# A change to a kernel

A Trainium2 kernel in raw Bass for eight cores. Each change is traced through the code before it is run; then its result is given, and at the end why.

## The inputs

From the reference program:

~~~python
D_MODEL = 1024
BATCH = 16
SEQ = 2048
DEPTH = 1
D_FF = 2816
N_HEADS = 8
QK_NOPE_DIM = 64
QK_ROPE_DIM = 32
QK_HEAD_DIM = QK_NOPE_DIM + QK_ROPE_DIM
V_HEAD_DIM = 64
Q_LORA_RANK = 384
KV_LORA_RANK = 256
CONV_DIM = 1024
CONV_WIDTH = 3
ROPE_THETA = 10000.0
Q_BLOCK = 128
NORM_EPS = 1e-6
ATTN_OUT_DIM = N_HEADS * V_HEAD_DIM
N_BRANCHES = 2
IN_SIZES = (Q_LORA_RANK, KV_LORA_RANK, QK_ROPE_DIM, CONV_DIM, CONV_DIM, CONV_DIM, D_MODEL, D_MODEL)
IN_DIM = sum(IN_SIZES)
IN_SPLITS = tuple(int(s) for s in np.cumsum(IN_SIZES)[:-1])
kernel_name = "hybrid_mla_shortconv_macaron_block"
def setup_inputs(seed: int = 0) -> dict:
    key = jax.random.key(seed)
    ks = jax.random.split(key, 32)
    def w(k, shape, fan_in):
        return jax.random.normal(k, shape, jnp.float32) * fan_in ** -0.5
    def gain(k, n):
        return 1.0 + 0.02 * jax.random.normal(k, (n,), jnp.float32)
    positions = jnp.broadcast_to(jnp.arange(SEQ, dtype=jnp.int32)[None, :], (BATCH, SEQ))
    return {
        "x": jax.random.normal(ks[0], (BATCH, SEQ, D_MODEL), jnp.float32),
        "positions": positions,
        "ffn1_norm": gain(ks[1], D_MODEL),
        "ffn1_w_gate": w(ks[2], (D_MODEL, D_FF), D_MODEL),
        "ffn1_w_up": w(ks[3], (D_MODEL, D_FF), D_MODEL),
        "ffn1_w_down": w(ks[4], (D_FF, D_MODEL), D_FF),
        "mix_norm": gain(ks[5], D_MODEL),
        "w_in": w(ks[6], (D_MODEL, IN_DIM), D_MODEL),
        "gate_bias": 0.01 * jax.random.normal(ks[7], (N_BRANCHES * D_MODEL,), jnp.float32),
        "q_a_norm": gain(ks[8], Q_LORA_RANK),
        "w_uq": w(ks[9], (Q_LORA_RANK, N_HEADS * QK_HEAD_DIM), Q_LORA_RANK),
        "kv_a_norm": gain(ks[10], KV_LORA_RANK),
        "w_uk": w(ks[11], (KV_LORA_RANK, N_HEADS * QK_NOPE_DIM), KV_LORA_RANK),
        "w_uv": w(ks[12], (KV_LORA_RANK, N_HEADS * V_HEAD_DIM), KV_LORA_RANK),
        "q_head_norm": gain(ks[13], QK_HEAD_DIM),
        "k_head_norm": gain(ks[14], QK_HEAD_DIM),
        "w_proj_attn": w(ks[15], (ATTN_OUT_DIM, D_MODEL), ATTN_OUT_DIM),
        "conv_w": w(ks[16], (CONV_WIDTH, CONV_DIM), CONV_WIDTH),
        "w_proj_conv": w(ks[17], (CONV_DIM, D_MODEL), CONV_DIM),
        "w_out": w(ks[18], (D_MODEL, D_MODEL), D_MODEL),
        "ffn2_norm": gain(ks[19], D_MODEL),
        "ffn2_w_gate": w(ks[20], (D_MODEL, D_FF), D_MODEL),
        "ffn2_w_up": w(ks[21], (D_MODEL, D_FF), D_MODEL),
        "ffn2_w_down": w(ks[22], (D_FF, D_MODEL), D_FF),
    }
~~~

## The kernel

This version passes the check below. Parts that the changes do not touch are left out, as marked.

~~~python
import math
import numpy as np
import concourse.bass as bass
import concourse.mybir as mybir
from concourse.bass_utils import run_bass_kernel_spmd
F32 = mybir.dt.float32
BF16 = mybir.dt.bfloat16
I32 = mybir.dt.int32
AF = mybir.ActivationFunctionType
ALU = mybir.AluOpType
AX = mybir.AxisListType
NCORES = 8
S = 2048
D = 1024
DFF = 2816
NH = 8
# ... lines 17 to 19 left out
TOK = 4096
G = 512
TPG = G // 128
NG = TOK // G
GPS = S // G
NTILE = TOK // 128
NFC = DFF // 128
NPAIR = NFC // 2
UNIT = 1024
NU = TOK // UNIT
UT = UNIT // 128
# ... lines 31 to 94 left out
    for (n, F) in plan:
# ... lines 96 to 127 left out
CONV0 = 4
# ... lines 129 to 131 left out
GBLK = {"P1": (0, 0), "P2": (1, 1), "P6": (5, 2), "P7": (2, 4), "P5": (4, 3), "P4": (3, 6), "P3": (6, 5)}
DORD = ("P1", "P2", "P6", "P5", "P7", "P3", "P4")
DBLK = {"P1": 0, "P2": 1, "P6": 2, "P5": 3, "P7": 4, "P3": 5, "P4": 6}
DBANKS = {"A": (1, 6), "B": (5, 4), "C": (2, 0)}
DCHAIN = {"P1": "A", "P2": "B", "P6": "A", "P5": "C", "P7": "A", "P3": "C", "P4": "A"}
GP = 2 * NU * NPAIR
DP = 2 * NU * 4
# ... lines 139 to 145 stand in the diff
def ring_order(plan):
    off = {"xc": 1024, "gc": 0, "gb": 2048, "ga": 1536, "gt": 2560, "wa": 1024, "wc": 0}
    order, first = [], {}
    for s in plan:
        if s[0] not in DENSE or s[3] != 1 or s[0] == "po" and s[2] % TPG:
# ... lines 151 to 158 left out
def weave(*streams):
    items = []
    for k, st in enumerate(streams):
        total = sum(c for c, _ in st) or 1.0
        at = 0.0
        for n, (c, steps) in enumerate(st):
            items.append((at / total, k, n, steps))
            at += c
    items.sort(key=lambda x: x[:3])
    return [s for it in items for s in it[3]]
# ... lines 169 to 188 left out
def qkv_stream(g):
    t0 = g * TPG
    out = [(0.5, ([("CSL", g)] if g else []) + [("CS", g), ("F", t0)])]
    for tt in range(TPG):
        t = t0 + tt
        if tt + 1 < TPG:
            out.append((1.0, [("F", t + 1)]))
        out.append((1.0, [("MQ", t)]))
        out.append((1.0, [("MK", t)]))
        out.append((1.0, [("B", t)]))
    return out
def dense_tile(kind, g, c):
    return [(0.5, [(kind, g, c, 0)]), (0.5, [(kind, g, c, 1)])]
def conv_stream(g, c0, c1):
    out = []
    for c in range(c0, c1):
        for kind in ("xc", "gc", "gb"):
            out += dense_tile(kind, g, c)
    return out
# ... lines 208 to 220 left out
    return [("HT", g, tt) for tt in range(TPG)]
def load_h(g):
    return [(1.0, [s]) for s in load_steps(g)]
def ffn_unit(fu):
    first, last = fu % NU == 0, fu % NU == NU - 1
# ... lines 226 to 235 stand in the diff
                p.append(("M1", fu - 1, 3, 1))
# ... lines 237 to 283 stand in the diff
    for n in range(UT):
        p.append(("NA", n))
        p.append(("NB", n))
        if n:
            p.append(("NC", n - 1))
# ... lines 289 to 296 stand in the diff
            fill = proj_stream(g - 1) + conv_stream(g, 0, 1) + outp_stream(g - 1) + conv_stream(g, 1, 8)
        else:
            fill = conv_stream(g, CONVP if g else CONV0, 8)
        nxt = qkv_stream(g + 1) + [(2.0, [])] if gi < GPS - 1 else []
        side = []
        if gi and g + 2 < NG:
# ... lines 303 to 312 stand in the diff
            p += weave(proj_stream(g) + conv_stream(g + 1, 0, CONVP) + outp_stream(g), qkv_stream(g + 1) + [(1.0, [])],
                       [(16.0, [])] + load_h(g + 3))
    p += [("HB", NU, k) for k in range(UT)] + [("LD", NU, 0)]
    p += weave(proj_stream(NG - 1) + outp_stream(NG - 1), [(1.0, []), (1.0, [("TS", NU)])])
    for fu in range(NU, 2 * NU):
# ... lines 318 to 320 left out
def PE_COUNT(s):
# ... lines 322 to 325 left out
    return {"G1": 56, "DP": 77, "F": 16, "MQ": 6, "MK": 4, "S": 1, "AV": 1}.get(s[0], 0)
# ... lines 327 to 336 left out
class Queue:
    def __init__(self, e, sem):
        self.e = e
        self.sem = sem
        self.past = {}
    def wait_ge(self, name, val):
        if val > self.past.get(name, 0):
# ... lines 344 to 350 stand in the diff
    nc = bass.Bass("TRN2", target_bir_lowering=False, dynamic_dma_scratch_size=6144)
    woff = {}
    o = 0
    for n, F in weight_plan():
        woff[n] = (o, F)
        o += F
# ... lines 357 to 359 left out
    for n, F in mix_plan():
        moff[n] = (o, F)
        o += F
    MTOT = o
    x_d = nc.dram_tensor("x", [TOK, D], F32, kind="ExternalInput").ap()
    pos_d = nc.dram_tensor("pos", [128, NTILE], I32, kind="ExternalInput").ap()
# ... lines 366 to 369 left out
    out_d = nc.dram_tensor("out", [TOK, D], F32, kind="ExternalOutput").ap()
    x1_d = nc.dram_tensor("x1s", [TOK, D], F32).ap()
    x2_d = nc.dram_tensor("x2s", [TOK, D], F32).ap()
    xh_d = nc.dram_tensor("xhs", [TOK, D], BF16).ap()
    xf_d = nc.dram_tensor("xfs", [TOK, D], BF16).ap()
    cs_d = nc.dram_tensor("css", [128, 2, NTILE * 16], F32).ap()
    wm_d = nc.dram_tensor("wms", [128, MTOT], BF16).ap()
    names = list(SEMS)
    for pre, k in (("xin", UT), ("xr", 4), ("xs", 4), ("xo", 4), ("xq", 4), ("ring", NRING), ("slot", 4), ("wd", 3), ("xm", 2),
                   ("ht", 3), ("tl", 2), ("csr", 2)):
        names += [f"{pre}{i}" for i in range(k)]
    sem = {n: nc.alloc_semaphore(n) for n in names}
# ... lines 382 to 385 left out
    cur = [(nc.sbuf_base + 31) // 32 * 32]
    def mk(name, shape, dt):
        nb = (2 if dt == BF16 else 4) * math.prod(shape)
        t = nc.alloc_sbuf_tensor_at(name, [128] + list(shape), dt, offset=cur[0])
        cur[0] = (cur[0] + nb + 31) // 32 * 32
        assert cur[0] <= HI, (name, cur[0], HI)
        return t
# ... lines 393 to 400 left out
    lms = mk("lms", [2, 8], F32)
    lrl = mk("lrl", [2, 8], F32)
    lr2 = mk("lr2", [2, 8], F32)
# ... lines 404 to 407 left out
    krt = mk("krt", [64], F32)
    kro = mk("kro", [2, 32], F32)
    carry = mk("carry", [8, 2], F32)
    dscr = [mk(f"dscr{i}", [1032], F32) for i in range(2)]
    msq = mk("msq", [2, 8], F32)
    mrr = mk("mrr", [2, 8], F32)
    R0 = cur[0]
    def at(pos):
        cur[0] = R0 + pos
    KB = 1024
    A_HB, A_SLOT, A_ACT, A_WD, A_SROT, A_TMP, A_GM = 0, 28 * KB, 56 * KB, 100 * KB, 177 * KB, 188 * KB, 202 * KB
    assert R0 + 206 * KB <= HI, (R0, HI)
# ... lines 420 to 422 left out
    assert cur[0] == R0 + A_ACT
    act = mk("act", [4, NPAIR, 512], BF16)
    wdT = mk("wdT", [7, NPAIR, 512], BF16)
    assert cur[0] == R0 + A_SROT
    srot = [mk(f"srot{i}", [NPAIR, 128], BF16) for i in range(4)]
    tmp = [[mk(f"tmp{'gu'[x]}{k}", [512], F32) for x in range(2)] for k in range(3)]
    sg = mk("sg", [512], F32)
    assert cur[0] == R0 + A_GM
    growm = mk("growm", [D], F32)
    xr = []
    for i in (2, 3):
        at(A_SLOT + i * 7 * KB)
        xr.append(mk(f"xr{i}", [D], F32)[:])
    xr += [b[:, 0:D] for b in dscr]
    xm_lo = []
    for i in (2, 3):
        at(A_SLOT + i * 7 * KB + 4 * KB)
        xm_lo.append(mk(f"xm{i}", [D], BF16))
    xm_hi = []
    for i in (2, 3):
        at(A_ACT + (i * NPAIR + 9) * KB)
        xm_hi.append(mk(f"xmh{i}", [D], BF16))
    at(A_WD)
    xin0 = [mk(f"xin0_{i}", [D], F32) for i in range(UT)]
    xn0 = [mk(f"xn0_{i}", [D], BF16) for i in range(UT)]
# ... lines 448 to 461 stand in the diff
    CQ = mk("CQ", [TPG, 128], F32)
    glat = mk("glat", [640], F32)
# ... lines 464 to 477 stand in the diff
    at(A_ACT)
    KTg = [None] + [mk(f"KT{i}", [TPG, NH, 128], BF16) for i in range(1, GPS)]
    Vg = [None] + [mk(f"V{i}", [TPG, 4, 192], BF16) for i in range(1, GPS)]
    xo.append(mk("xo1", [G], F32))
    assert cur[0] <= R0 + A_WD
    at(A_WD)
    hT = [None, mk("hT1", [8, G], BF16), None]
    at(A_WD + 11 * KB)
# ... lines 486 to 492 left out
    assert cur[0] <= R0 + A_SROT
    at(A_WD + 8 * KB)
    xo.append(mk("xo2", [G], F32))
    assert cur[0] <= R0 + A_WD + 11 * KB
# ... lines 497 to 499 left out
    assert cur[0] <= R0 + A_TMP
# ... lines 501 to 504 left out
    at(A_TMP + 12 * KB)
    xo.append(mk("xo3", [G], F32))
    assert cur[0] <= R0 + A_GM
# ... lines 508 to 511 left out
        return banks[:, i, :]
    def KTt(st):
        return KTg[st // TPG][:, st % TPG]
    def Vt(st):
        return Vg[st // TPG][:, st % TPG]
# ... lines 517 to 525 stand in the diff
        return n // UT + 1
    def xm_of(j, h):
        return (xm_hi if j == 3 else xm_lo)[h]
    def xr_of(j, h):
        return xr[2 * (j % 2) + h]
# ... lines 531 to 553 left out
    T1 = T1b[:].rearrange("p (h d) -> p h d", h=NH)
    q2 = banks[:, QBANK:QBANK + 2, :].rearrange("p a (h d) -> p (a h) d", d=128)
    def tensor_program(e):
# ... lines 557 to 559 left out
        def dense_bank(kind, g, c, half):
            t = tile_no[kind, g, c]
            if half == 0 or kind == "wa":
                if t < 3:
                    q.wait_ge("ds", 7 * DP // 2)
# ... lines 565 to 568 left out
        for s in plan:
            kind = s[0]
            if kind == "NC":
                n = s[1]
                q.wait_ge("ident", 16)
                q.wait_ge("nxn", n + 1)
# ... lines 575 to 578 left out
            elif kind == "G1":
# ... lines 580 to 593 left out
                for name, x in PORD:
# ... lines 595 to 621 left out
                    wa, hb = GBLK[name]
# ... lines 623 to 625 left out
                    i.then_inc(sem["pp"], 1)
# ... lines 627 to 662 left out
                    i.then_inc(sem["dp"], 1)
# ... lines 664 to 680 left out
                i.then_inc(sem["la"], 1)
                for k in range(8):
                    i = e.matmul(bk(VBANK)[:, 0:320], lhsT=h[:, k, tsl], rhs=wlat[:, k, 384:704], start=k == 0, stop=k == 7)
                i.then_inc(sem["lb"], 1)
# ... lines 685 to 734 left out
            elif kind in DENSE:
# ... lines 736 to 738 left out
                if half == 0 or kind == "wa":
# ... lines 740 to 750 left out
                    elif kind == "po" and c == 0:
                        q.wait_ge("mrg", 8 * (g + 1))
                for k in range(4) if kind == "wa" else range(4 * half, 4 * half + 4):
                    last = k == (3 if kind == "wa" else 7)
# ... lines 755 to 762 left out
                    i = e.matmul(b, lhsT=l_, rhs=r_, start=k == 0, stop=last)
                if half:
                    i.then_inc(sem[kind], 1)
    def scalar_program(e):
        q = Queue(e, sem)
        def scratch(what, g, c):
            k = chunk_no[what, g, c]
            if k < 2:
                q.wait_ge(f"xs{2 + k}", 16 * NG)
                q.wait_ge("mxn", NTILE)
            else:
# ... lines 774 to 777 left out
                else:
                    q.wait_ge("mrg", 8 * pg + pc + 1)
            return dscr[k % 2]
        for s in plan:
            kind = s[0]
            if kind == "NA":
                n = s[1]
# ... lines 785 to 793 stand in the diff
                d = 4 * fu + j
                q.wait_ge("ds", 7 * d + 6 + h)
                q.wait_ge(f"xm{h}", 16 * d)
                e.activation(out=xm_of(j, h)[:], in_=xr_of(j, h), func=AF.Square, scale=1.0 / 32.0,
                             accum_out=msq[:, h, 0:1]).then_inc(sem["msq"], 1)
            elif kind == "RS":
                j = s[1]
                q.wait_ge("rope", 8 * (j + 1) - 1)
                e.activation(out=dscr[0][:, 0:512] if j else dscr[0][:, 512:1024], in_=dscr[1][:, 0:512], func=AF.Sin).then_inc(sem["rope"], 1)
            elif kind == "G1":
                _, fu, c = s
                m = NPAIR * fu + c
                if fu == NU and c == 0:
                    q.wait_ge("at", 4 * NG)
                for x in range(2):
                    q.wait_ge("pp", pp(m, "P1", x))
                    q.wait_ge("mp", 2 * (m - 1) + 1)
                    e.activation(out=tmp[0][x][:], in_=gbank(c, "P1", x), func=AF.Copy).then_inc(sem["cp"], 1)
                q.wait_ge("pp", pp(m, "P6", 0))
                q.wait_ge("md", 2 * m)
                e.activation(out=tmp[1][0][:], in_=gbank(c, "P6", 0), func=AF.Copy).then_inc(sem["cp"], 1)
                q.wait_ge("ad", 6 * m + 1)
                e.activation(out=tmp[0][0][:], in_=tmp[0][0][:], func=AF.Silu).then_inc(sem["si"], 1)
                q.wait_ge("pp", pp(m, "P6", 1))
                e.activation(out=tmp[1][1][:], in_=gbank(c, "P6", 1), func=AF.Copy).then_inc(sem["cp"], 1)
            elif kind == "G2":
                _, fu, c = s
                m = NPAIR * fu + c
                for x in range(2):
                    q.wait_ge("pp", pp(m, "P7", x))
                    q.wait_ge("mp", 2 * m)
                    e.activation(out=tmp[2][x][:], in_=gbank(c, "P7", x), func=AF.Copy).then_inc(sem["cp"], 1)
                q.wait_ge("ad", 6 * m + 3)
                e.activation(out=tmp[2][0][:], in_=tmp[2][0][:], func=AF.Silu).then_inc(sem["si"], 1)
                q.wait_ge("pp", pp(m, "P4", 0))
                if fu == NU and c == 0:
                    q.wait_ge("xq3", 16 * 2 * NG)
                e.activation(out=sg[:], in_=gbank(c, "P4", 0), func=AF.Silu).then_inc(sem["si"], 1)
            elif kind == "G3":
                _, fu, c = s
                m = NPAIR * fu + c
                q.wait_ge("ad", 6 * m + 5)
                e.activation(out=tmp[1][0][:], in_=tmp[1][0][:], func=AF.Silu).then_inc(sem["si"], 1)
            elif kind == "F":
                t = s[1]
                b = t % 2
                q.wait_ge("q5a", t + 1)
                q.wait_ge("lms", t - 1)
                q.wait_ge("lsq", 3 * t)
                e.activation(out=junk[:, 0:384], in_=bk(QBANK)[:, 0:384], func=AF.Square, scale=isq,
                             accum_out=lac[:, b, 0:1]).then_inc(sem["lsq"], 1)
                q.wait_ge("krt", t + 1)
                e.activation(out=junk[:, 384:640], in_=bk(VBANK)[:, 0:256], func=AF.Square, scale=isk,
                             accum_out=lac[:, b, 1:2]).then_inc(sem["lsq"], 1)
                e.activation(out=junk[:, 640:672], in_=bk(VBANK)[:, 256:288], func=AF.Square, scale=ish,
                             accum_out=lac[:, b, 2:3]).then_inc(sem["lsq"], 1)
# ... lines 850 to 854 left out
            elif kind == "MK":
# ... lines 856 to 859 left out
                e.activation(out=SQk, in_=bk(QBANK).rearrange("p (h d) -> p h d", h=NH), func=AF.Square,
                             scale=ish).then_inc(sem["sqk"], 1)
# ... lines 862 to 893 left out
    def vector_program(e):
        q = Queue(e, sem)
        def slot_sums(q, e, fu, c, x):
            r0 = 4 * (2 * (NPAIR * fu + c) + x)
            w = slots[(2 * c + x) % 4]
            q.wait_ge(f"slot{(2 * c + x) % 4}", slot_no(fu, c))
            if c == 1 and fu:
                q.wait_ge(f"xm{x}", 16 * (4 * min(fu, NU) - 1))
            e.tensor_tensor(out=w[:, 4], in0=w[:, 2], in1=w[:, 3], op=ALU.add).then_inc(sem["ss"], 1)
            q.wait_ge("ss", r0 + 1)
            e.tensor_tensor(out=w[:, 5], in0=w[:, 4], in1=w[:, 0], op=ALU.subtract).then_inc(sem["ss"], 1)
            e.tensor_tensor(out=w[:, 2], in0=w[:, 0], in1=w[:, 2], op=ALU.subtract).then_inc(sem["ss"], 1)
            q.wait_ge("ss", r0 + 2)
            e.tensor_tensor(out=w[:, 6], in0=w[:, 1], in1=w[:, 5], op=ALU.subtract).then_inc(sem["ss"], 1)
        def token_sum(q, e, fu, k):
            if fu == 0:
                q.wait_ge("hc", UT)
            else:
                q.wait_ge("hb", 16 * UT * fu)
                q.wait_ge("pp", 14 * NPAIR * fu)
            q.wait_ge("ts", 4 * fu + (0, 1, 0, 2)[k])
            o, a, b = ((12, 16, 0), (8, 20, 12), (16, 20, 16), (24, 4, 8))[k]
            e.tensor_tensor(out=hB[:, o:o + 4], in0=hB[:, a:a + 4], in1=hB[:, b:b + 4], op=ALU.subtract).then_inc(sem["ts"], 1)
        def down_sum(q, e, fu, j, k):
            d = 4 * fu + j
            a = act[:, :, :, j * 128:(j + 1) * 128]
            s1, s2, s4 = (srot[(3 * j + n) % 4][:] for n in range(3))
            if k == 0:
                e.tensor_tensor(out=s1, in0=a[:, 2], in1=a[:, 3], op=ALU.add).then_inc(sem["dsm"], 1)
            elif k == 1:
                q.wait_ge("dsm", 4 * d + 1)
                if j:
                    q.wait_ge("dp", 7 * (d - 1) + 4)
                e.tensor_tensor(out=s2, in0=s1, in1=a[:, 0], op=ALU.subtract).then_inc(sem["dsm"], 1)
            elif k == 2:
                q.wait_ge("dsm", 4 * d + 1)
                e.tensor_tensor(out=a[:, 2], in0=a[:, 0], in1=a[:, 2], op=ALU.subtract).then_inc(sem["dsm"], 1)
            else:
                q.wait_ge("dsm", 4 * d + 2)
                if j:
                    q.wait_ge("dp", 7 * (d - 1) + 3)
                e.tensor_tensor(out=s4, in0=a[:, 1], in1=s2, op=ALU.subtract).then_inc(sem["dsm"], 1)
        def mix_norm(q, e, fu, j, h):
# ... lines 937 to 939 left out
            e.scalar_tensor_tensor(out=xm_of(j, h)[:], in0=xr_of(j, h), scalar=mrr[:, h, 0:1], in1=growm[:],
                                   op0=ALU.mult, op1=ALU.mult).then_inc(sem["mxn"], 1)
        for s in plan:
            kind = s[0]
            if kind == "NB":
                n = s[1]
# ... lines 946 to 951 stand in the diff
                n = s[1]
                q.wait_ge("ptr", n + 1)
                tv = bk(n).bitcast(BF16).rearrange("p (a b) -> p a b", a=8)
                p0 = 16 * (n // 4)
                e.tensor_copy(out=hB[:, p0:p0 + 8, (n % 4) * 128:(n % 4 + 1) * 128], in_=tv).then_inc(sem["hc"], 1)
            elif kind == "TS":
                for k in range(4):
                    token_sum(q, e, s[1], k)
                for x in range(2):
                    slot_sums(q, e, s[1], 0, x)
            elif kind == "M2":
                _, fu, j, h = s
                mix_norm(q, e, fu, j, h)
            elif kind == "WT":
                _, fu, k = s
                k0 = 4 * (NPAIR * (fu // NU) + k)
                q.wait_ge(f"wd{k % 3}", wd_no(fu, k))
                w = wdT[:, :, k, :]
                e.tensor_tensor(out=w[:, 3], in0=w[:, 4], in1=w[:, 0], op=ALU.subtract).then_inc(sem["wt"], 1)
                q.wait_ge("wt", k0 + 1)
                e.tensor_tensor(out=w[:, 2], in0=w[:, 5], in1=w[:, 3], op=ALU.subtract).then_inc(sem["wt"], 1)
                e.tensor_tensor(out=w[:, 4], in0=w[:, 5], in1=w[:, 4], op=ALU.subtract).then_inc(sem["wt"], 1)
                q.wait_ge("wt", k0 + 2)
                e.tensor_tensor(out=w[:, 6], in0=w[:, 1], in1=w[:, 2], op=ALU.subtract).then_inc(sem["wt"], 1)
            elif kind == "G1":
                _, fu, c = s
                m = NPAIR * fu + c
                for x in range(2):
                    t = tmp[0][x][:]
                    q.wait_ge("pp", pp(m, "P2", x))
                    q.wait_ge("cp", 6 * m + 1 + x)
                    e.tensor_tensor(out=t, in0=t, in1=gbank(c, "P2", x), op=ALU.add).then_inc(sem["ad"], 1)
            elif kind == "G2":
                _, fu, c = s
                m = NPAIR * fu + c
                for x in range(2):
                    t = tmp[2][x][:]
                    q.wait_ge("pp", pp(m, "P5", x))
                    q.wait_ge("cp", 6 * m + 5 + x)
                    e.tensor_tensor(out=t, in0=t, in1=gbank(c, "P5", x), op=ALU.add).then_inc(sem["ad"], 1)
                    if x == 0 and c + 1 < NPAIR:
                        slot_sums(q, e, fu, c + 1, 0)
            elif kind == "G3":
                _, fu, c = s
                m = NPAIR * fu + c
                t = tmp[1][0][:]
                q.wait_ge("pp", pp(m, "P3", 0))
                q.wait_ge("cp", 6 * m + 3)
                e.tensor_tensor(out=t, in0=t, in1=gbank(c, "P3", 0), op=ALU.add).then_inc(sem["ad"], 1)
                q.wait_ge("pp", pp(m, "P4", 1))
                q.wait_ge("si", 4 * m + 3)
                if fu and c == 0:
                    q.wait_ge("dp", 28 * fu)
                if c == 9:
                    for h in range(2):
                        q.wait_ge(f"xm{h}", 16 * 4 * min(fu, NU))
                e.tensor_tensor(out=act[:, 1, c, :], in0=sg[:], in1=gbank(c, "P4", 1), op=ALU.mult).then_inc(sem["md"], 1)
                t = tmp[1][1][:]
                q.wait_ge("pp", pp(m, "P3", 1))
                q.wait_ge("cp", 6 * m + 4)
                e.tensor_tensor(out=t, in0=t, in1=gbank(c, "P3", 1), op=ALU.add).then_inc(sem["ad"], 1)
                q.wait_ge("ad", 6 * m + 6)
                q.wait_ge("si", 4 * m + 4)
                e.tensor_tensor(out=act[:, 2, c, :], in0=tmp[1][0][:], in1=t, op=ALU.mult).then_inc(sem["md"], 1)
                if c + 1 < NPAIR:
                    slot_sums(q, e, fu, c + 1, 1)
# ... lines 1018 to 1027 stand in the diff
                d = 4 * fu + j
                x1, x2 = xr_of(j, 0), xr_of(j, 1)
                for n, name in enumerate(DORD):
                    x = x2 if name in ("P5", "P7", "P4") else x1
                    hf = slice(0, 512) if name in ("P1", "P2", "P4") else slice(512, 1024)
# ... lines 1033 to 1038 left out
                    if name in ("P2", "P7"):
                        q.wait_ge("ds", 7 * d + n)
                    elif name == "P3":
                        q.wait_ge("ds", 7 * d + 3)
                    q.wait_ge("dp", 7 * d + n + 1)
                    e.scalar_tensor_tensor(out=x[:, hf], in0=bk(DBANKS[DCHAIN[name]][j % 2]), scalar=0.5, in1=x[:, hf],
                                           op0=ALU.mult, op1=ALU.add).then_inc(sem["ds"], 1)
                    if j < 3 and 3 <= n < 6:
# ... lines 1047 to 1057 stand in the diff
                _, j, part = s
                r0 = 8 * j
                posi = dscr[1][:, 512:512 + NTILE].bitcast(I32)
                posf = dscr[1][:, 544:544 + NTILE]
                tA, tB = dscr[0][:, 0:512], dscr[1][:, 0:512]
                tC, tK = dscr[0][:, 512:1024], dscr[1][:, 512:1024]
# ... lines 1064 to 1066 left out
                if j == 0 and part == 0:
# ... lines 1068 to 1071 left out
                    e.tensor_tensor(out=tA.rearrange("p (t f) -> p t f", f=16),
                                    in0=posf[:, :, None].broadcast_to([128, NTILE, 16]),
                                    in1=par[:, None, P_INVF:P_INVF + 16].broadcast_to([128, NTILE, 16]),
# ... lines 1075 to 1080 left out
                if part == 0:
                    e.tensor_scalar(out=tB, in0=tA, scalar1=0.0 if j else 0.5 * math.pi, scalar2=None, op0=ALU.add).then_inc(sem["rope"], 1)
                    q.wait_ge("rope", r0 + 1)
                    e.tensor_scalar(out=tC.bitcast(I32), in0=tB, scalar1=1.0 / TWO_PI, scalar2=None, op0=ALU.mult).then_inc(sem["rope"], 1)
                    q.wait_ge("rope", r0 + 2)
                    e.tensor_copy(out=tK, in_=tC.bitcast(I32)).then_inc(sem["rope"], 1)
                else:
                    q.wait_ge("rope", r0 + 3)
                    e.scalar_tensor_tensor(out=tB, in0=tK, scalar=-C1, in1=tB, op0=ALU.mult, op1=ALU.add).then_inc(sem["rope"], 1)
                    q.wait_ge("rope", r0 + 4)
                    e.scalar_tensor_tensor(out=tB, in0=tK, scalar=-C2, in1=tB, op0=ALU.mult, op1=ALU.add).then_inc(sem["rope"], 1)
                    q.wait_ge("rope", r0 + 5)
# ... lines 1093 to 1099 left out
            elif kind == "WLAT":
                q.wait_ge("setd", 5)
                q.wait_ge("pp", 14 * GP // 2)
                e.tensor_copy(out=CQ[:, :, 0:64], in_=gqn[:, None, :].broadcast_to([128, TPG, 64])).then_inc(sem["setd"], 1)
            elif kind == "CS":
# ... lines 1105 to 1107 left out
                for dst, base in ((CQ[:, :, 64:128], P_GQR), (ckr[:, g % 2], P_GKR)):
                    for j in range(2):
                        e.tensor_tensor(
                            out=dst[:, :, 32 * j:32 * j + 32].rearrange("p t (a f) -> p t a f", a=2),
                            in0=cs[g % 2][:, j, :].rearrange("p (t f) -> p t f", f=16)[:, :, None, :].broadcast_to([128, TPG, 2, 16]),
                            in1=par[:, None, base + 32 * j:base + 32 * j + 32].rearrange("p t (a f) -> p t a f", a=2).broadcast_to([128, TPG, 2, 16]),
                            op=ALU.mult).then_inc(sem["ck"], 1)
            elif kind == "F":
# ... lines 1116 to 1125 stand in the diff
                e.tensor_tensor(out=qk5[b][:, 0:384], in0=bk(QBANK)[:, 0:384], in1=glat[:, 0:384], op=ALU.mult).then_inc(sem["q5a"], 1)
                q.wait_ge("lb", t + 1)
                e.tensor_tensor(out=qk5[b][:, 384:640], in0=bk(VBANK)[:, 0:256], in1=glat[:, 384:640], op=ALU.mult).then_inc(sem["q5b"], 1)
                q.wait_ge("ck", 4 * (g + 1))
                q.wait_ge("kro", t)
                e.tensor_tensor(out=krt[:], in0=bk(VBANK)[:, 256:320], in1=ckr[:, g % 2, tt, :], op=ALU.mult).then_inc(sem["krt"], 1)
            elif kind == "MQ":
# ... lines 1133 to 1136 left out
                e.tensor_tensor(out=T1, in0=q2, in1=CQ[:, t % TPG, None, :].broadcast_to([128, NH, 128]), op=ALU.mult).then_inc(sem["t1"], 1)
# ... lines 1138 to 1160 left out
            elif kind == "gc" and s[3]:
                _, g, c, _ = s
                sx = dscr[chunk_no["conv", g, c] % 2]
# ... lines 1164 to 1205 left out
    def gpsimd_program(e):
        q = Queue(e, sem)
        pieces = mix_plan()
        for s in plan:
# ... lines 1210 to 1214 left out
            elif kind == "NA":
# ... lines 1216 to 1221 left out
                q.wait_ge("nxn", n - 1)
                e.tensor_tensor(out=rr[:, b, 0:1], in0=ssq[:, b, 1:2], in1=nhalf[:, 0:1], op=ALU.pow).then_inc(sem["nrr"], 1)
            elif kind == "M1":
# ... lines 1225 to 1229 left out
                q.wait_ge("mxn", n - 1)
                e.tensor_tensor(out=mrr[:, b, 0:1], in0=msq[:, b, 1:2], in1=nhalf[:, 0:1], op=ALU.pow).then_inc(sem["mrr"], 1)
            elif kind == "LD":
                _, fu, c = s
                m = NPAIR * fu + c
                off = woff[f"f{fu // NU + 1}w{c}"][0]
                for x in range(2):
                    sl = (2 * c + x) % 4
                    if c >= 2:
# ... lines 1239 to 1245 stand in the diff
                    elif fu and c == 0:
                        q.wait_ge("pp", 14 * NPAIR * fu)
                    elif fu:
                        q.wait_ge(f"xs{x}", 16 * 2 * fu)
                        if fu < NU:
                            q.wait_ge("mxn", 8 * (fu - 1) + 5 + x)
                    e.dma_start(out=slots[sl][:, 0:4, :].rearrange("p a n -> p (a n)"),
                                in_=ws_d[:, off + 2048 * x:off + 2048 * x + 2048]).then_inc(sem[f"slot{sl}"], 16)
            elif kind == "WD":
                _, fu, k = s
                off = woff[f"f{fu // NU + 1}d{k}"][0]
                if k == 0:
                    if fu == 0:
                        q.wait_ge("hc", UT)
                    else:
                        q.wait_ge("po", 8 * NG)
                        for i in range(4):
                            q.wait_ge(f"xq{i}", 16 * 2 * NG)
                if k >= 3:
                    q.wait_ge("wt", 4 * (NPAIR * (fu // NU) + k - 2))
# ... lines 1266 to 1268 left out
            elif kind == "G1":
                _, fu, c = s
                m = NPAIR * fu + c
                q.wait_ge("si", 4 * m + 1)
                q.wait_ge("ad", 6 * m + 2)
                if fu and c == 0:
                    q.wait_ge("dp", 28 * fu)
                e.tensor_tensor(out=act[:, 0, c, :], in0=tmp[0][0][:], in1=tmp[0][1][:], op=ALU.mult).then_inc(sem["mp"], 1)
            elif kind == "G2":
                _, fu, c = s
                m = NPAIR * fu + c
                q.wait_ge("si", 4 * m + 2)
                q.wait_ge("ad", 6 * m + 4)
                if c == 9:
                    for h in range(2):
                        q.wait_ge(f"xm{h}", 16 * 4 * min(fu, NU))
                e.tensor_tensor(out=act[:, 3, c, :], in0=tmp[2][0][:], in1=tmp[2][1][:], op=ALU.mult).then_inc(sem["mp"], 1)
            elif kind == "CAST":
                i = s[1]
                nm, F = pieces[i]
                off, mo = woff[nm][0], moff[nm][0]
                e.dma_start(out=wm_d[:, mo:mo + F], in_=ws_d[:, off:off + F]).then_inc(sem["cast" if i < 10 else "castb"], 16)
            elif kind == "ONES":
                q.wait_ge("dp", 7 * DP // 2)
                for h in range(2):
                    q.wait_ge(f"xm{h}", 16 * NTILE // 2)
                for i in range(GPS):
                    e.memset(Vg[i][:, :, :, 64:128], 1.0).then_inc(sem["ones"], 1)
# ... lines 1297 to 1301 left out
                e.tensor_tensor(out=kro[:, b, :], in0=krt[:, 0:32], in1=krt[:, 32:64], op=ALU.add).then_inc(sem["kro"], 1)
                q.wait_ge("lsq", 3 * t + 3)
                q.wait_ge("hm", 2 * (t - 1))
                e.tensor_scalar(out=lms[:, b, 0:3], in0=lac[:, b, 0:3], scalar1=EPS, scalar2=1.0, op0=ALU.add, op1=ALU.mult).then_inc(sem["lms"], 1)
# ... lines 1306 to 1308 left out
                e.tensor_tensor(out=lrl[:, b, 0:2], in0=lms[:, b, 0:2], in1=nhalf[:, 0:2], op=ALU.pow).then_inc(sem["lrl"], 1)
                q.wait_ge("lrl", t + 1)
                e.tensor_tensor(out=lr2[:, b, 0:2], in0=lrl[:, b, 0:2], in1=lrl[:, b, 0:2], op=ALU.mult).then_inc(sem["lr2"], 1)
# ... lines 1312 to 1381 left out
            elif kind == "wc" and s[3]:
                _, g, c, _ = s
                sx = dscr[chunk_no["proj", g, c] % 2]
# ... lines 1385 to 1388 left out
                e.tensor_tensor(out=mrgT[:, c, :], in0=sx[:, 0:512], in1=sx[:, 512:1024], op=ALU.add).then_inc(sem["mrg"], 1)
    def sync_program(e):
# ... lines 1391 to 1393 left out
        def store_norm(fu, j, h):
            q.wait_ge("mxn", 2 * (4 * fu + j) + h + 1)
            r0 = tile_of(fu, j, h) * 128
            e.dma_start(out=xh_d[r0:r0 + 128, :], in_=xm_of(j, h)[:]).then_inc(sem[f"xm{h}"], 16)
        def load_ring(r):
            kind, g, c, nm, off, F = ring_list[r]
            q.wait_ge("cast" if nm.startswith("conv") else "castb", 160)
            if r < NRING:
                q.wait_ge("dp", 7 * DP // 2 - 4)
# ... lines 1403 to 1406 left out
            e.dma_start(out=ring[r % NRING][:, 0:F], in_=wm_d[:, mo:mo + F]).then_inc(sem[f"ring{r % NRING}"], 16)
        def load_xo(g, j):
            tt, hf = j % TPG, j // TPG
            if g == 0 and j < 4:
                for k in range(4):
                    q.wait_ge(f"xs{k}", 16 * NG)
                for k in range(2):
                    q.wait_ge(f"xm{k}", 16 * NTILE // 2)
            q.wait_ge(f"xq{j % 4}", 16 * (2 * g + j // 4))
            r0 = (g * TPG + tt) * 128
            e.dma_start(out=xo[j % 4][:], in_=x1_d[r0:r0 + 128, hf * 512:(hf + 1) * 512]).then_inc(sem[f"xo{j % 4}"], 16)
        for s in plan:
            kind = s[0]
            if kind == "LD" and s[1:] == (0, 0):
                e.dma_start(out=par[:], in_=par_d[:, :]).then_inc(sem["par"], 16)
                e.dma_start(out=growm[:], in_=row_d[0:1, D:2 * D].broadcast_to([128, D])).then_inc(sem["growm"], 16)
# ... lines 1423 to 1434 stand in the diff
                            q.wait_ge(f"tl{k}", 16 * NTILE // 2)
                        q.wait_ge("tk", 16 * NTILE)
# ... lines 1437 to 1446 stand in the diff
                if n % UT == 0:
                    g0 = 0 if n < UT * NU else 2 * D
                    e.dma_start(out=grow_of(n)[:], in_=row_d[0:1, g0:g0 + D].broadcast_to([128, D])).then_inc(sem["grow"], 16)
            elif kind == "NB" and s[1] >= UT:
# ... lines 1451 to 1461 stand in the diff
                    q.wait_ge("t1", NTILE)
                    q.wait_ge("q5b", NTILE)
                    q.wait_ge("ck", 4 * NG)
                p0 = 16 * (tt // 4)
                r0 = (n % NTILE) * 128
                e.dma_start_transpose(out=hB[:, p0:p0 + 8, (tt % 4) * 128:(tt % 4 + 1) * 128],
                                      in_=xf_d[r0:r0 + 128, :]).then_inc(sem["hb"], 16)
            elif kind == "HT":
                _, g, tt = s
                n = g * TPG + tt
                q.wait_ge(f"xm{n % UT // 4}", 16 * (4 * (n // UT) + n % 4 + 1))
                if g < 3:
                    q.wait_ge("dp", 7 * DP // 2 - (0 if g else 6))
# ... lines 1475 to 1478 left out
            elif kind == "M2":
                _, fu, j, h = s
                store_norm(fu, j, h)
            elif kind == "POS":
                e.dma_start(out=dscr[1][:, 512:512 + NTILE].bitcast(I32), in_=pos_d[:, :]).then_inc(sem["pos"], 16)
            elif kind == "RS":
                j = s[1]
                q.wait_ge("rope", 8 * (j + 1))
                e.dma_start(out=cs_d[:, j, :], in_=dscr[0][:, 0:512] if j else dscr[0][:, 512:1024]).then_inc(sem["cswb" if j else "cswa"], 16)
            elif kind == "XR":
                _, fu, j = s
                for h in range(2):
                    r = 2 * (j % 2) + h
                    tile = tile_of(fu, j, h)
                    if j == 0:
                        q.wait_ge("pp", 14 * (NPAIR * fu + 10))
                    else:
# ... lines 1496 to 1502 stand in the diff
                        q.wait_ge("mrg", 8 * NG)
                    src = x_d if fu < NU else x2_d
                    e.dma_start(out=xr_of(j, h), in_=src[tile * 128:(tile + 1) * 128, :]).then_inc(sem[f"xr{r}"], 16)
            elif kind == "ST":
# ... lines 1507 to 1510 left out
                for h in range(2):
                    r = 2 * (j % 2) + h
                    tile = tile_of(fu, j, h)
                    q.wait_ge("ds", 7 * (4 * fu + j) + 6 + h)
                    dst = x1_d if fu < NU else out_d
                    e.dma_start(out=dst[tile * 128:(tile + 1) * 128, :], in_=xr_of(j, h)).then_inc(sem[f"xs{r}"], 16)
            elif kind == "WLAT":
                q.wait_ge("cast", 160)
                q.wait_ge("pp", 14 * GP // 2)
                mo, F = moff["lat"]
                e.dma_start(out=wlat[:].rearrange("p k n -> p (k n)"), in_=wm_d[:, mo:mo + F]).then_inc(sem["wl0"], 16)
                mo, F = moff["uqkv"]
                e.dma_start(out=wuq[:], in_=wm_d[:, mo:mo + F]).then_inc(sem["wl1"], 16)
                e.dma_start(out=glat[:], in_=row_d[0:1, 3 * D:3 * D + 640].broadcast_to([128, 640])).then_inc(sem["glat"], 16)
            elif kind == "RL":
                load_ring(s[1])
            elif kind == "CSL":
# ... lines 1528 to 1530 left out
                q.wait_ge("ck", 4 * (g - 1))
                e.dma_start(out=cs[g % 2][:], in_=cs_d[:, :, g * TPG * 16:(g + 1) * TPG * 16]).then_inc(sem[f"csr{g % 2}"], 16)
            elif kind == "F":
                t = s[1]
                b = t % 2
                q.wait_ge("q5a", t + 1)
                q.wait_ge("q5b", t + 1)
                q.wait_ge("uv", t - 1)
                e.dma_start_transpose(out=lt5[b][:], in_=qk5[b][:]).then_inc(sem[f"tl{b}"], 16)
# ... lines 1540 to 1552 left out
            elif kind in DENSE and s[3]:
# ... lines 1554 to 1556 left out
                if kind == "po":
                    q.wait_ge("ox", 8 * g + c + 1)
                    r0 = (g * TPG + c % TPG) * 128
# ... lines 1560 to 1611 left out
~~~

## The check

Each version is built for the chip and then run in the instruction-level simulator with its race detector on. The run must end, and the outputs must be finite and agree with the reference within bounds. A version can fail by a data race, a semaphore race, a deadlock, NaN or inf, wrong values, a read of memory that it has not written, or a refusal by the build. The simulator fills memory that was never written with NaN and refuses most reads of bytes that still belong to an earlier tile.

## Change 1, to the kernel above

~~~diff
--- before.py
+++ after.py
@@ -139,7 +139,7 @@
 def pp(m, name, x):
     return 14 * m + PORD.index((name, x)) + 1
 def xf_no(n):
-    return n - UT + 1
+    return (n - UT) // 2 + 1
 def heads_of(g):
     return NH * (4 * (g % GPS) + 4)
 STEP0 = [sum(heads_of(k) for k in range(g)) for g in range(NG + 1)]
@@ -226,10 +226,12 @@
     f1 = fu < NU
     p = []
     for c in range(NPAIR):
-        if 1 <= c + 1 < NPAIR:
+        if c + 1 < NPAIR:
             p.append(("LD", fu, c + 1))
         if first:
             p += [("WD", fu, k) for k in ((8, 9) if c == 8 else (10,) if c == 9 else (c,) if c < 8 else ())]
+        if fu == NU - 1 and c % 2:
+            p.append(("CAST", 15 + c // 2))
         p.append(("G1", fu, c))
         if f1 and not first and c < 2:
             if c == 0:
@@ -237,47 +239,46 @@
             p.append(("M2", fu - 1, 3, c))
         if first and c > 0:
             p += [("WT", fu, k) for k in ((9, 10) if c == 10 else (c - 1,))]
+        n0 = UT * (fu + 1)
         if not last and 2 <= c < 2 + UT:
-            p.append(("NB", UT * (fu + 1) + c - 2))
-        if fu == 0:
-            if c == 1:
+            p.append(("NA", n0 + c - 2))
+        if not last and 3 <= c < 3 + UT:
+            p.append(("NB", n0 + c - 3))
+        if not last:
+            p += [("XL", n0 + k) for k in ((c - 1,) if 1 <= c < 3 else (c - 1,) if 3 <= c < 1 + UT else ())]
+        if fu == NU - 1:
+            if c == 2:
                 p.append(("POS",))
-            if c in (3, 4, 5, 6):
-                p.append(("RP", (c - 3) // 2, (c - 3) % 2))
-            if c in (5, 7):
-                p.insert(-1 if c == 5 else len(p), ("RS", (c - 5) // 2))
+            if 4 <= c < 8:
+                p.append(("RP", (c - 4) // 2, c % 2))
+            if c in (6, 8):
+                p.insert(-1 if c == 6 else len(p), ("RS", (c - 6) // 2))
         p.append(("G2", fu, c))
-        if not last and 1 <= c < 1 + UT:
-            p.append(("NA", UT * (fu + 1) + c - 1))
-        if not last and c < UT:
-            p.append(("XL", UT * (fu + 1) + c))
         if c == NPAIR - 1:
             p += [("XR", fu, 0), ("XR", fu, 1)]
         p.append(("G3", fu, c))
     p.append(("DS", fu))
-    if not last:
-        p.append(("LD", fu + 1, 0))
     for j in range(4):
-        if f1:
+        if fu < NU - 1:
             p += [("CAST", i) for i in CASTS[fu][j]]
-        if fu == NU - 1 and j == 1:
-            p += [("WLAT",), ("CSL", 0)]
+        if j == 2 and not last:
+            p.append(("LD", fu + 1, 0))
+        if j > 1:
+            p.append(("XR", fu, j))
         p.append(("DP", fu, j))
+        if not last:
+            p += [("HB", fu + 1, k) for k in range(3 * j, min(3 * j + 3, UT))]
+        if fu == NU - 1 and j == 2:
+            p += [("WLAT",), ("CSL", 0), ("CS", 0)]
         if fu == NU - 1 and j == 3:
             p += load_steps(0) + [("RL", r) for r in range(NRING)]
-        if not last and j < 2:
-            p += [("HB", fu + 1, 4 * j + k) for k in range(4)]
-        if 1 <= j and j + 1 < 4:
-            p.append(("XR", fu, j + 1))
         p.append(("ST", fu, j))
         if f1:
             p.append(("M1", fu, j, 0))
             if j < 3 or last:
                 p.append(("M1", fu, j, 1))
-    if f1 and last:
-        p += [("M2", fu, 3, 0), ("M2", fu, 3, 1)]
     return p
-CASTS = [[[0, 1], [2, 3], [4], []], [[5, 6], [7, 8], [9], []], [[10, 11], [12, 13], [14], []], [[15, 16], [17, 18], [19], []]]
+CASTS = [[[5 * u], [5 * u + 1, 5 * u + 2], [5 * u + 3], [5 * u + 4]] for u in range(3)]
 def make_plan():
     p = [("SETUP",)]
     p += [("XL", n) for n in range(UT)] + [("LD", 0, 0)]
@@ -289,8 +290,9 @@
     p += [("NC", UT - 1), ("TS", 0)]
     for fu in range(NU):
         p += ffn_unit(fu)
+    p += [("F", 0), ("M2", NU - 1, 3, 0), ("M2", NU - 1, 3, 1)]
+    p += weave(conv_stream(0, 0, CONV0), qkv_stream(0)[1:], [(2.0, [])] + load_h(1) + load_h(2) + [(2.0, [])])
     p.append(("ONES",))
-    p += weave(conv_stream(0, 0, CONV0), qkv_stream(0), [(2.0, [])] + load_h(1) + load_h(2) + [(2.0, [])])
     for g in range(NG):
         gi = g % GPS
         if gi:
@@ -303,10 +305,10 @@
             side = [(6.0, [])] + load_h(g + 2) + [(1.0, [])]
         elif g == NG - 1:
             n0 = UT * NU
-            side = [(1.0, [("XL", n0)])]
+            side = [(1.0, [("XL", n0), ("XL", n0 + 1)])]
             for k in range(UT):
                 side.append((1.0, [("NA", n0 + k)]))
-                side.append((1.0, [("NB", n0 + k)] + ([("XL", n0 + k + 1)] if k + 1 < UT else [])))
+                side.append((1.0, [("NB", n0 + k)] + ([("XL", n0 + k + 2)] if k + 2 < UT else [])))
             side.append((1.0, []))
         p += weave(([] if gi else [(8.0, [])]) + attn_stream(g), fill, nxt, side)
         if gi == GPS - 1 and g < NG - 1:
@@ -344,7 +346,7 @@
             self.past[name] = val
             self.e.wait_ge(self.sem[name], val)
 SEMS = ("msq mms mrr mxn growm par ident trib glat pos cswa cswb grow nsq nms nrr nxn ptr hc rope setd hgb nh "
-        "pp cp ad si md mp ss ts dp ds dsm xf hb wt cast castb ones ck la lb lsq q5a q5b krt kro lms lrl lr2 "
+        "pp cp ad si md mp ss ts dp ds dsm xf0 xf1 hb wt cast castb ones ck la lb lsq q5a q5b krt kro lms lrl lr2 "
         "uq uk uv sqq sqk vv t1 rq rk hm hr hq qf kf1 kf2 tq tk sc exp msk av acr xoc rec at "
         "xc gc gb ga gt wa wc po zx u tap cv cin cout tha thb ma mb mrg ox wl0 wl1").split()
 def build_program():
@@ -448,14 +450,13 @@
     grow0 = mk("grow0", [D], F32)
     ident = mk("identb", [128], BF16)
     at(A_SROT)
-    xin1 = mk("xin1", [D], F32)
-    xn1 = mk("xn1", [D], BF16)
+    xn1 = [mk(f"xn1_{i}", [D], BF16) for i in range(2)]
     grow1 = mk("grow1", [D], F32)
     at(A_SLOT)
-    xin2 = mk("xin2", [D], F32)
-    xn2 = mk("xn2", [D], BF16)
+    xin2 = [mk(f"xin2_{i}", [D], F32) for i in range(2)]
+    xn2 = [mk(f"xn2_{i}", [D], BF16) for i in range(2)]
     grow2 = mk("grow2", [D], F32)
-    assert cur[0] <= R0 + A_SLOT + 14 * KB
+    assert cur[0] <= R0 + A_SLOT + 21 * KB
     at(A_HB)
     wlat = mk("wlat", [8, LATW], BF16)
     wuq = mk("wuqkv", [5120], BF16)
@@ -464,14 +465,14 @@
     cs = [mk(f"cs{i}", [2, TPG * 16], F32) for i in range(2)]
     assert cur[0] <= R0 + A_SLOT
     at(A_SLOT)
+    ckr = mk("ckr", [2, TPG, 64], F32)
+    qk5 = [mk(f"qk5_{i}", [640], BF16) for i in range(2)]
+    lt5 = [mk(f"lt5_{i}", [5, 128], BF16) for i in range(2)]
+    junk = mk("junk", [768], BF16)
+    T1b = mk("T1", [1024], F32)
     SQ = mk("SQ", [1280], F32)
-    T1b = mk("T1", [1024], F32)
-    junk = mk("junk", [768], BF16)
     qf = mk("qf", [NH, 128], BF16)
     kf = mk("kf", [NH, 128], BF16)
-    qk5 = [mk(f"qk5_{i}", [640], BF16) for i in range(2)]
-    lt5 = [mk(f"lt5_{i}", [5, 128], BF16) for i in range(2)]
-    ckr = mk("ckr", [2, TPG, 64], F32)
     attnT = [mk("attnT0", [4, G], BF16)]
     xo = [mk("xo0", [G], F32)]
     assert cur[0] <= R0 + A_ACT
@@ -517,9 +518,10 @@
     def xin_of(n):
         if n < UT:
             return xin0[n][:], f"xin{n}", 16
-        return (xin2 if n // UT == NU else xin1)[:], "xin0", 16 * (n - UT + 2)
+        b = n % 2
+        return xin2[b][:] if n // UT == NU else dscr[b][:, 0:D], f"xin{b}", 16 * ((n - UT) // 2 + 2)
     def xn_of(n):
-        return xn0[n] if n < UT else (xn2 if n // UT == NU else xn1)
+        return xn0[n] if n < UT else (xn2 if n // UT == NU else xn1)[n % 2]
     def grow_of(n):
         return grow0 if n < UT else (grow2 if n // UT == NU else grow1)
     def grow_no(n):
@@ -785,9 +787,9 @@
                 xa, name, val = xin_of(n)
                 q.wait_ge(name, val)
                 q.wait_ge("nms", n - 1)
-                if n > UT:
-                    q.wait_ge("xf", 16 * xf_no(n - 1))
-                e.activation(out=xn_of(n)[:], in_=xa, func=AF.Square, scale=1.0 / 32.0,
+                if n >= UT:
+                    q.wait_ge("md", 2 * NPAIR * (n // UT - 1) + 2 * (n % UT + 2))
+                e.activation(out=sg[:].bitcast(BF16) if n >= UT and n // UT != NU else xn_of(n)[:], in_=xa, func=AF.Square, scale=1.0 / 32.0,
                              accum_out=ssq[:, n % 2, 0:1]).then_inc(sem["nsq"], 1)
             elif kind == "M1":
                 _, fu, j, h = s
@@ -946,6 +948,8 @@
                 xa, name, val = xin_of(n)
                 q.wait_ge("grow", 16 * grow_no(n))
                 q.wait_ge("nrr", n + 1)
+                if n >= UT + 2:
+                    q.wait_ge(f"xf{n % 2}", 16 * xf_no(n - 2))
                 e.scalar_tensor_tensor(out=xn_of(n)[:], in0=xa, scalar=rr[:, n % 2, 0:1], in1=grow_of(n)[:],
                                        op0=ALU.mult, op1=ALU.mult).then_inc(sem["nxn"], 1)
             elif kind == "NC":
@@ -1018,10 +1022,11 @@
             elif kind == "DS":
                 fu = s[1]
                 n = UT * (fu + 2) if fu % NU < NU - 1 else UT * (fu + 1)
-                q.wait_ge("xf", 16 * xf_no(n - 1))
+                for k in (n - 2, n - 1):
+                    q.wait_ge(f"xf{k % 2}", 16 * xf_no(k))
                 q.wait_ge("mp", 2 * NPAIR * (fu + 1))
                 q.wait_ge("md", 2 * NPAIR * (fu + 1))
-                for k in range(4):
+                for k in range(2):
                     down_sum(q, e, fu, 0, k)
             elif kind == "DP":
                 _, fu, j = s
@@ -1047,11 +1052,11 @@
                         down_sum(q, e, fu, j + 1, n - 3)
                         if n == 5:
                             down_sum(q, e, fu, j + 1, 3)
+                    if j == 0 and n < 2:
+                        down_sum(q, e, fu, 0, n + 2)
                     if fu % NU < NU - 1:
-                        if j == 2 and n == 0:
-                            token_sum(q, e, fu + 1, 0)
-                        elif j == 3 and n in (0, 3, 4):
-                            token_sum(q, e, fu + 1, {0: 1, 3: 2, 4: 3}[n])
+                        if j == 3 and n in (0, 2, 3, 4):
+                            token_sum(q, e, fu + 1, {0: 0, 2: 1, 3: 2, 4: 3}[n])
                         elif j == 3 and n >= 5:
                             slot_sums(q, e, fu + 1, 0, n - 5)
             elif kind == "RP":
@@ -1116,10 +1121,6 @@
                 t = s[1]
                 b = t % 2
                 g, tt = t // TPG, t % TPG
-                if t == 0:
-                    for h in range(2):
-                        q.wait_ge(f"xs{h}", 16 * NG)
-                        q.wait_ge(f"xm{h}", 16 * NTILE // 2)
                 q.wait_ge("glat", 16)
                 q.wait_ge("la", t + 1)
                 q.wait_ge(f"tl{b}", 16 * (t // 2))
@@ -1239,7 +1240,8 @@
                         q.wait_ge("pp", pp(m - 2, "P3", x))
                     elif fu == NU:
                         if c == 0:
-                            q.wait_ge("xf", 16 * xf_no(UT * (NU + 1) - 1))
+                            for k in range(2):
+                                q.wait_ge(f"xf{k}", 16 * xf_no(UT * (NU + 1) - 2 + k))
                         else:
                             q.wait_ge("wa", 8 * NG)
                             q.wait_ge("xq0", 16 * 2 * NG)
@@ -1423,12 +1425,10 @@
             elif kind == "XL":
                 n = s[1]
                 xa, name, val = xin_of(n)
-                if n >= UT:
-                    q.wait_ge("nxn", n)
                 if n >= UT * NU:
                     stored_x2(n % NTILE)
-                if n % UT == 0 and n:
-                    if n == UT * NU:
+                if n // UT == NU:
+                    if n % UT == 0:
                         q.wait_ge("uv", NTILE)
                         q.wait_ge("qf", NTILE)
                         for k in range(2):
@@ -1437,10 +1437,19 @@
                         q.wait_ge("tq", 16 * NTILE)
                         q.wait_ge("rk", NTILE)
                         q.wait_ge("lsq", 3 * NTILE)
-                    else:
-                        q.wait_ge("dp", 28 * (n // UT - 1))
-                        if n == UT * (NU + 1):
+                    elif n % UT > 1:
+                        q.wait_ge("nxn", n - 1)
+                elif n >= UT and n % UT < 2:
+                    u = n // UT - 1
+                    q.wait_ge(f"xs{2 + n % 2}", 16 * 2 * u)
+                    q.wait_ge("mxn", min(NTILE, 8 * u - 1 + n % 2) if u else 0)
+                    if n % UT == 0:
+                        q.wait_ge("dp", 28 * u)
+                        if u == NU:
                             q.wait_ge("av", STEP0[NG])
+                            q.wait_ge("mrg", 8 * NG)
+                elif n >= UT:
+                    q.wait_ge("nxn", n - 1)
                 src = x2_d if n >= UT * NU else x_d
                 r0 = (n % NTILE) * 128
                 e.dma_start(out=xa, in_=src[r0:r0 + 128, :]).then_inc(sem[name], 16)
@@ -1451,11 +1460,11 @@
                 n = s[1]
                 q.wait_ge("nxn", n + 1)
                 r0 = (n % NTILE) * 128
-                e.dma_start(out=xf_d[r0:r0 + 128, :], in_=xn_of(n)[:]).then_inc(sem["xf"], 16)
+                e.dma_start(out=xf_d[r0:r0 + 128, :], in_=xn_of(n)[:]).then_inc(sem[f"xf{n % 2}"], 16)
             elif kind == "HB":
                 _, fu, tt = s
                 n = UT * fu + tt
-                q.wait_ge("xf", 16 * xf_no(n))
+                q.wait_ge(f"xf{n % 2}", 16 * xf_no(n))
                 q.wait_ge("pp", 14 * NPAIR * fu)
                 if fu == NU:
                     q.wait_ge("uv", NTILE)
@@ -1496,7 +1505,9 @@
                         q.wait_ge(f"xs{r}", 16 * (2 * fu + j // 2))
                         if fu <= NU and (fu or j > 1):
                             q.wait_ge("mxn", min(8 * NU, 8 * fu + 2 * (j - 2) + h + 1))
-                    if fu == 0 and j == 1:
+                        if j == 1 and fu % NU < NU - 1:
+                            q.wait_ge("nxn", UT * (fu + 2))
+                    if fu == NU - 1 and j == 1:
                         q.wait_ge("cswa", 16)
                         q.wait_ge("cswb", 16)
                     elif fu == NU and j == 1:
~~~

### Trace

**1. Hunks in order.**
- `xf_no` becomes `(n - UT) // 2 + 1`, for two semaphores.
- `ffn_unit`: some CAST moves; NA, NB and XL slide later in a unit; POS, RP and RS move from `fu == 0` to `fu == NU - 1`; XR, HB, LD and WLAT/CS move in the down phase; the last M2 pair moves out.
- `CASTS` is cut to three units.
- `make_plan`: F 0 goes ahead of the M2 pair; ONES goes after the first weave; XL runs two ahead in the last group.
- `xf` becomes `xf0`, `xf1`.
- `xn1` and `xn2` are doubled, `xin2` is doubled, and `xin1` goes, with `dscr[b]` in its place.
- The A_SLOT buffers are reordered.
- `xin_of`, `xn_of`; scalar NA (square into `sg`, `md` wait); vector NB (`xf` wait).
- DS and DP order; F loses its `xs`/`xm` waits; LD, XL, NB and HB waits; XR gains an `nxn` wait and its `cswa` wait moves.

**2. Numbers.** UT = 1024/128 = 8, NU = 4, NPAIR = 11, NTILE = 32. Semaphore `xin0`: n=0 gives 16, n=8 expects 16*(0+2)=32, n=10 expects 48, n=30 expects 16*13, n=32 expects 16*14. One increment per even tile matches. `xin1` for n=9 expects 32, after n=1. `xf0`: n=8 is 1, n=10 is 2; `xf1`: n=9 is 1. Counts agree.

**3. Space.** `xn1` pair plus `grow1` is 4+4 = 8 KiB in the 11 KiB from A_SROT to A_TMP. `xin2` pair 8, `xn2` pair 4, `grow2` 4: 16 KiB against the new assert of 21. The slot reorder permutes the same buffers, apart from alignment: every size is a multiple of 32 bytes. No refusal.

**4. CAST list.** Three units give `5*u` .. `5*u+4`, so 0..14. Unit 3 gives 15 + c//2 for c = 1,3,5,7,9: 15..19. Twenty casts, each once; the first ten still count 160 on `cast`. Closed.

**5. XL, NA, NB within a unit.** XL at c=1..8 loads k=0..7, NA at c=2..9, NB at c=3..10. XL for k=0,1 writes `dscr[k]`, which is also `xr[2+k]`. It waits `xs{2+k}` at 16*2*u, and `mxn` at 8u-1 and 8u. For u=1 that is mxn 7 and 8: exactly tile j=3, h=0 and h=1 of unit 0. Later XLs wait `nxn` n-1, which is NB of n-2, the last reader of that half. Order holds.

**6. `sg` as scratch.** NA at c = n%UT+2 waits md 22*fu + 2c, which is both multiplies of G3 at c-1, hence the last read of `sg`. At n=8, c=2: md 4. DVE has G3(1) before NB at c=3, so no cycle. Is the write by the G2 Silu ordered after NA's write? The G2 Silu waits ad 6m+3; that DVE add waits cp 6m+5, a ScalarE copy issued after NA. The Trainium skill makes ScalarE strict FIFO, so the copy's completion closes it. 1024 bf16 fill the 2 KiB of `sg` exactly.

**7. XR against XL.** XR(fu,1) loads dscr after `nxn` UT*(fu+2). NB for k=7 is at c=10, ahead of G2 on DVE, while XR on sync follows it. No cycle, and the last read of dscr by NB is covered.

**8. POS in unit 3.** Its statement is `e.dma_start(out=dscr[1][:, 512:512 + NTILE].bitcast(I32), in_=pos_d[:, :])`, with no wait. In unit 0 nothing had used `dscr[1]`. In unit 3, c=2, what used it last? `xr += [b[:, 0:D] for b in dscr]` makes `xr[3]` = `dscr[1][:, 0:1024]`; `ST` for (2,3), h=1 issues a DMA that reads it into x1_d and increments `xs3`. That is the sixth increment, 96. Which sync wait reaches xs3 at 96 before POS?

XL would, but unit 3 is `last`, so it has no XL; XL in unit 2 waited only 64, and XR(2,3) waited 16*(4+1)=80 at most. Between ST(2,3) and POS, sync has M2(2,3,0) and M2(2,3,1), which wait `mxn`. That covers VectorE's read, not the store's. Gpsimd LD waits `xs0` and `xs1` only. Columns 512..543 lie inside the stored 1024, so the bytes overlap.

**9. Does the queue order them?** Both DMAs go out on sync. The Trainium skill's DMA page states that completion is not FIFO per issuing engine, and that only the completion semaphore gives an order. The code treats its own queue so too: XR waits `xs{r}` before reloading the same `xr`, though both are on sync. So the store's read of `dscr[1]` and POS's write are unordered. ST's own opening lines are left out, but a wait placed before the store cannot order its completion.

**10. RP in unit 3.** RP writes tA and tC in `dscr[0]`, tB and tK in `dscr[1]`. The ST(2,3) store of `xr[2]` reads `dscr[0]`, counted on `xs2`. The printed RP lines wait `rope`; some are left out, and RP itself is not altered. From unit 0 it would have needed no `xs` wait. Not needed for the finding.

**11. The last group's NA, n = 32..39.** Scalar NA keeps `out=xn_of(n)[:]` for n//UT == NU, hence `xn2[n%2]`. The old wait on `xf` of n-1 is gone; the new one sits in vector NB. Take n=34: NA writes `xn2[0]`. NB 32's store, on sync, reads `xn2[0]` and increments `xf0`. NA 34 waits `xin0` (XL 34, itself after `nxn` 33), `nms` 33 and md, the last long satisfied. NB 34 waits xf0 for n=32, and NB 34 runs after NA 34. XL 34's completion says nothing of the earlier store. A second unordered pair, write against DMA read.

**12. Buffers at A_SLOT.** ckr 2 KiB, qk5 2.5, lt5 2.5, junk 1.5, T1 4: 12.5 KiB, below `xr[0]` at 14 KiB. So F 0, which writes qk5 and junk, no longer touches xr or xm, which explains its lost waits. SQ spans 12.5 to 17.5 KiB and meets `xr[0]`; the waits of MQ and MK are partly left out, so no claim is made there.

**13. HB, DS, DP.** HB waits `xf{n%2}` at xf_no(n), and pp of the unit. Token sums now all run in j=3 at n = 0,2,3,4, with `ts` counts unchanged. DS does k=0,1 and DP j=0 does k=2,3 at n=0,1. The summed planes are still made before j=0 needs more of them as far as the printed lines show; the PE waits are left out.

**14. Weighing.** No build refusal and no cycle appears. Two unordered pairs do: POS in unit 3 over `dscr[1]` while the store of `xr[3]` may still read it, and NA 34 over `xn2[0]` while its store may still read it. The first comes earlier in the run and rests wholly on printed lines. The forecast is a data race, first at POS against the ST(2,3) store.

Verdict before the run: it fails with a data race (chance of passing: 7 in 100).

### Result

The version failed with a semaphore race.

~~~text
SemaphoreRace: SP (I-33352) increments semaphore 199:xin0 from 16 to 32 and is not ordered after Activation (I-17512)'s wait for it >= 16, which can be met by SP (I-33341) (incremented it to 16) and also by this update: on hardware the wait may pass after either.
~~~

## Trying a fix

The message says that SP's second increment of `xin0`, 16 to 32, is not ordered after Activation's wait for 16. That wait is NA 0's; the increment is XL 8's. The old XL waited `nxn` at n. The new branch for `n % UT < 2` has u = 0, so `xs2`, `mxn` and `dp` are all awaited at 0, which `Queue.wait_ge` drops. A repair must restore `nxn` at the unit's first number: it follows every earlier NA, and XL 9 follows in SP order. It also orders the `grow` reload. Three dropped store waits need the same care: POS against `xs2`/`xs3`, NA 34 to 39 against `xf`, and the `xs`/`xm` waits of F 0, since SQ meets `xr[0]`; the left-out MQ lines likely do not supply those, and F 1 can.

~~~diff
--- before.py
+++ after.py
@@ -790,4 +790,6 @@
                 if n >= UT:
                     q.wait_ge("md", 2 * NPAIR * (n // UT - 1) + 2 * (n % UT + 2))
+                if n // UT == NU and n % UT > 1:
+                    q.wait_ge(f"xf{n % 2}", 16 * xf_no(n - 2))
                 e.activation(out=sg[:].bitcast(BF16) if n >= UT and n // UT != NU else xn_of(n)[:], in_=xa, func=AF.Square, scale=1.0 / 32.0,
                              accum_out=ssq[:, n % 2, 0:1]).then_inc(sem["nsq"], 1)
@@ -1122,4 +1124,8 @@
                 b = t % 2
                 g, tt = t // TPG, t % TPG
+                if t == 1:
+                    for h in range(2):
+                        q.wait_ge(f"xs{h}", 16 * NG)
+                        q.wait_ge(f"xm{h}", 16 * NTILE // 2)
                 q.wait_ge("glat", 16)
                 q.wait_ge("la", t + 1)
@@ -1442,4 +1448,5 @@
                 elif n >= UT and n % UT < 2:
                     u = n // UT - 1
+                    q.wait_ge("nxn", n // UT * UT)
                     q.wait_ge(f"xs{2 + n % 2}", 16 * 2 * u)
                     q.wait_ge("mxn", min(NTILE, 8 * u - 1 + n % 2) if u else 0)
@@ -1490,4 +1497,6 @@
                 store_norm(fu, j, h)
             elif kind == "POS":
+                for k in (2, 3):
+                    q.wait_ge(f"xs{k}", 16 * 2 * (NU - 1))
                 e.dma_start(out=dscr[1][:, 512:512 + NTILE].bitcast(I32), in_=pos_d[:, :]).then_inc(sem["pos"], 16)
             elif kind == "RS":
~~~

XL 8 now follows NB 7 and so NA 0's wait; later units wait for counts that are already due. POS waits for six stores per buffer, 96. NA 34 waits for NB 32's store, which stands earlier in the plan. F 1 waits for stores issued before it, and ScalarE follows through `q5a`. No new cycle appears in the printed order. The remaining risk is a second race from the moved steps, such as buffers at A_SLOT whose guards are left out. Chance of passing: 60 in 100.

The patched version passed the check.

The restored `nxn` wait cures the reported race; the pass is the simulator's, not a chip's. "A repair must restore `nxn`" is too strong: a wait on SP for the earlier loads' completion would also order the increments. The three other hunks were tested together with it and are not proven needed. "Three dropped store waits" is false for POS: it had no wait, and only moved. "Need the same care" is false for POS and for NA 34 to 39, as the ring rule below shows. The F 1 wait rests on a guess at left-out MQ lines.

## Why change 1 failed

The rule that decides: on a reused DMA semaphore, a DMA's increment that a wait did not count must be ordered after that wait, or after the increments that the wait counted. XL 8's was ordered after neither NA 0's wait nor XL 0's completion. Before the change `q.wait_ge("nxn", n)` gave that order to each XL from n = 8 on. The Trainium skill's DMA page agrees for a chip: with two DMAs in flight on one semaphore, the second's early engine completions can fill the count, so NA 0 could read a tile not fully landed.

The trace in hindsight. Step 5 went wrong. It tested `mxn` "For u=1" and closed with "Order holds", never putting u = 0 into the same lines. Step 2 checked only totals ("One increment per even tile matches") and never asked what holds the second increment back until the first wait has passed or the first load has completed. The removed `nxn` wait was printed in the diff.

Step 11 is false: "XL 34's completion says nothing of the earlier store". Within one ring a later packet's write comes after an earlier packet's read. XL 34 follows NB 32's store on SP, both move 128 partitions by 1024 elements and so are spread over the engines alike, and NA 34 waits for XL 34's full count. The store has then read `xn2[0]`, so this is no unordered pair.

Step 9's conclusion, that the store's read and POS's write are unordered, is false. It used the rule for completions, though this pair is a read and then a write on one queue, each over 128 partitions, where the same ring rule applies. Step 14's forecast of a data race rested on these two pairs. The run named neither. The patched version adds a wait at both, so its pass does not show whether either needed one.

To carry over. When a general wait before reloads is replaced by waits computed from a unit index, put in index 0 and see which waits vanish. Then, for each reused DMA semaphore, name what orders the next increment after the earlier wait, or after the increments which that wait counts.
